# A change to a kernel

A Trainium2 kernel in raw Bass. Each change is traced through the code before it is run; then its result is given, and at the end why.

## The inputs

From the reference program:

~~~python
D_MODEL = 1024
BATCH = 1
SEQ = 512
DEPTH = 2
CHUNK = 64
QBLK = 128
POOL_WIDTH = D_MODEL
POOL_GROUPS = 4
POOL_GROUP = POOL_WIDTH // POOL_GROUPS
POOL_WINDOWS = (2, 4, 8, 16)
DIFF_QK_DIM = 128
DIFF_V_DIM = 2 * DIFF_QK_DIM
DIFF_HEADS = D_MODEL // DIFF_V_DIM
DIFF_QK_WIDTH = DIFF_HEADS * 2 * DIFF_QK_DIM
DIFF_V_WIDTH = DIFF_HEADS * DIFF_V_DIM
ROT_DIM = DIFF_QK_DIM // 4
ROPE_THETA = 500000.0
N_BRANCHES = 2
IN_WIDTH = POOL_WIDTH + 2 * DIFF_QK_WIDTH + DIFF_V_WIDTH + N_BRANCHES * D_MODEL
FFN_HIDDEN = -(-8 * D_MODEL // (3 * 256)) * 256
NORM_EPS = 1e-6
HEAD_DIM = 64
BRANCH_WIDTH = D_MODEL
N_BRANCH = 3
SSM_INNER = BRANCH_WIDTH
SSM_HEAD_DIM = 64
SSM_HEADS = SSM_INNER // SSM_HEAD_DIM
SSM_GROUPS = 4
SSM_HEADS_PER_GROUP = SSM_HEADS // SSM_GROUPS
SSM_STATE = 128
SSM_CONV_DIM = SSM_INNER + 2 * SSM_GROUPS * SSM_STATE
CONV_WIDTH = 4
SSD_CHUNK = 128
SWA_HEADS = BRANCH_WIDTH // HEAD_DIM
SWA_KV_HEADS = 4
SWA_GROUP = SWA_HEADS // SWA_KV_HEADS
def setup_inputs(seed=0):
    out = dict(first_inputs(seed))
    for name, value in second_inputs(seed + 1).items():
        if name != "x":
            out[name + "_2"] = value
    return out
def setup_inputs(seed=0):
    import zlib
    import numpy as np
    out = dict(_drawn_inputs(seed))
    spreads = {}
    factors = {'q_norm_g': 5.807,
     'k_norm_g': 5.933,
     'lam_k2': 4.165,
     'subln_g': 4.354,
     'pool_scale': 4.314,
     'norm2_g': 2.721,
     'conv_b_2': 41.787,
     'sinks_2': 64.0,
     'gate_bias_2': 15.19,
     'norm_w_2': 3.75,
     'd_skip_2': 64.0,
     'ssm_norm_w_2': 5.798,
     'f_bias_2': 64.0}
    for name, (base, spread) in spreads.items():
        noise = np.random.default_rng([zlib.crc32(name.encode()), seed]).standard_normal(out[name].shape)
        drawn = base * np.exp(spread * noise) if base else spread * noise
        out[name] = __import__('jax').numpy.asarray(drawn.astype(out[name].dtype))
    for name, factor in factors.items():
        out[name] = (out[name] * factor).astype(out[name].dtype)
    return out
~~~

## The kernel

This version passes the check below. Parts that the changes do not touch are left out, as marked.

~~~python
import math
from contextlib import ExitStack
import numpy as np
import concourse.bass as bass
from concourse import mybir
F32 = mybir.dt.float32
F32R = mybir.dt.float32r
I32 = mybir.dt.int32
ALU = mybir.AluOpType
ACT = mybir.ActivationFunctionType
AX = mybir.AxisListType
P = 128
D = 1024
S = 512
DEPTH = 2
KT = D // P
QB = S // P
# ... lines 18 to 37 left out
NEG = -1.0e30
# ... lines 39 to 75 left out
        self.engine, self.sem, self.apart, self.n, self.seen = engine, sem, apart, 0, 0
# ... lines 77 to 84 left out
    def done(self):
        self.engine.wait_ge(self.sem, self.n)
        self.seen = self.n
    def done_before(self, last):
        self.engine.wait_ge(self.sem, self.n - last)
def program(nc, weights, par1, par2, const, norm_gains, x_in, out, NWAVES=NWAVES):
    ctx = ExitStack()
    with ctx:
# ... lines 93 to 96 left out
        psum = ctx.enter_context(nc.psum_tensor("banks", [P, 8, S], F32))
        def bank(n, m=1):
# ... lines 99 to 110 left out
        causal = sb("causal", [P, P])
# ... lines 112 to 148 left out
        cols = sb("cols", [P, 2, QB, 16], F32, second)
        ends = sb("ends", [P, 3, QB, 16], F32, second)
        t3 = ExitStack()
        cbuf = sb("cbuf", [P, 4, 3 + S], F32, t3)
        xd2 = sb("xd2", [P, 3, 256], F32, t3)
        btok = sb("btok", [P, 3, P], F32, t3)
        cbs = sb("cbs", [P, S], F32, t3)
# ... lines 156 to 188 left out
        xdt = merged[:, 4:6, :].rearrange("p a n -> p (a n)").rearrange("p (c n) -> p c n", c=QB)
# ... lines 190 to 205 left out
        act_own, dve_own = sem("act_own"), sem("dve_own")
        s_proj = [sem(f"projected_{b}") for b in "abc"]
        sems = {}
        def s(name):
            if name not in sems:
                sems[name] = sem(name)
            return sems[name]
# ... lines 213 to 261 left out
        def _(pe):
# ... lines 263 to 266 left out
            def tile_product(dst, p, unit, hi, lo, ks, step=1, start=True, stop=True):
                for i, k in enumerate(ks):
                    w = slice((unit + i * step) * P, (unit + i * step + 1) * P)
                    last_k = i == len(ks) - 1
                    pe.matmul(dst, whi[p][:, w], hi[:, k, :], start=start and i == 0, stop=False)
                    pe.matmul(dst, whi[p][:, w], lo[:, k, :], start=False, stop=False)
                    mm = pe.matmul(dst, wlo[p][:, w], hi[:, k, :], start=False, stop=stop and last_k)
# ... lines 274 to 289 left out
            def filler(products):
                steps = [(dst, p, unit, k) for dst, p, unit in products for k in range(KT)]
                def fill(count):
                    for _ in range(count):
                        dst, p, unit, k = steps.pop(0)
                        mm = tile_product(dst, p, unit + k, xhi, xlo, [k], start=k == 0, stop=k == KT - 1)
                    return mm
                return fill
            def wave_s_blocks(p, blocks, between=None, ks=range(KT)):
                for b in blocks:
                    dst = psum[:, 2 + b // 2, (b % 2) * 256:(b % 2) * 256 + 256]
                    t = slice(b * P, (b + 1) * P)
                    for k in ks:
                        w = slice(k * 256, (k + 1) * 256)
                        pe.matmul(dst, xhi[:, k, t], whi[p][:, w], start=k == 0, stop=False)
                        pe.matmul(dst, xlo[:, k, t], whi[p][:, w], start=False, stop=False)
                        mm = pe.matmul(dst, xhi[:, k, t], wlo[p][:, w], start=False, stop=k == KT - 1)
# ... lines 307 to 309 left out
            def column_sums(dst, src, tiles):
                for b in range(QB):
                    for i, t in enumerate(tiles):
                        mm = pe.matmul(dst[:, b:b + 1], src[:, t, b * P:(b + 1) * P], ones[:, 0:1],
# ... lines 314 to 339 left out
            def output_waves(first, q, name, L, it, between=None, operand=(yhi, ylo)):
# ... lines 341 to 343 left out
                if between is not None:
# ... lines 345 to 352 left out
                    start_wave(first, q % 2)
# ... lines 354 to 358 left out
                    start_wave(first + 1, (q + 1) % 2)
# ... lines 360 to 362 left out
                for i in range(0 if between is None else 2, 4):
                    wave_t(first + i, (q + i) % 2, *operand, ready if i == 0 else None, last_first=i == 3)
# ... lines 365 to 367 left out
            with pe.Fori(0, DEPTH) as L:
# ... lines 369 to 395 left out
                def head(h, first):
# ... lines 397 to 399 left out
                    if not first:
                        outputs_read(it)
                    tile_product(bank(2), 1, 0, xhi, xlo, range(KT))
                    if not first:
                        tail(it - 1, 0)
                    tile_product(bank(3), 1, KT, xhi, xlo, range(KT)).then_inc(wave_done, 1)
                    if not first:
# ... lines 407 to 429 left out
                    def scores(u):
# ... lines 431 to 433 left out
                        dst = psum[:, 4 + u % 3, 0:(i + 1) * P]
                        pe.matmul(dst, qk[:, c, i * P:(i + 1) * P], qk[:, 2 + c, 0:(i + 1) * P], start=True, stop=True)\
# ... lines 436 to 443 left out
                    fill = filler([(bank(0), 0, 0), (bank(1), 0, KT)])
# ... lines 445 to 451 left out
                    fill(4)
# ... lines 453 to 455 left out
                    fill(4)
                    turn(2)
                    scores(7)
                    fill(5)
                    turn(3)
                    fill(2)
# ... lines 462 to 467 left out
                    fill(1).then_inc(wave_done, 1)
# ... lines 469 to 481 left out
                    start_wave(base + W_DOWN + i, p, banks=False)
                    for f in (4, 5, 0, 1, 2, 3, 6, 7) if stop else (4, 5, 6, 7, 2, 3, 0, 1):
                        if start and f == 2:
                            pe.wait_ge(drained[1], base + W_DOWN + 1)
                        if start and f == 0:
                            pe.wait_ge(drained[0], base + W_DOWN + 3)
                        for k2 in range(2):
                            w = slice((k2 * KT + f) * P, (k2 * KT + f + 1) * P)
                            pe.matmul(bank(f), whi[p][:, w], hhi[:, k0 + k2, :], start=start and k2 == 0, stop=False)
                            pe.matmul(bank(f), whi[p][:, w], hlo[:, k0 + k2, :], start=False, stop=False)
                            mm = pe.matmul(bank(f), wlo[p][:, w], hhi[:, k0 + k2, :], start=False,
                                           stop=stop and k2 == 1)
                        if stop and f in (5, 1, 3):
                            mm.then_inc(s("down_pair"), 1)
                    mm.then_inc(wave_done, 1)
                down(0, 1, 2, start=True)
                pe.wait_ge(s("hidden"), FT * (L + 1))
                apart(pe)
                with pe.Fori(0, 4) as j:
                    down(2 * j + 1, 0, 4 * j + 4)
                    down(2 * j + 2, 1, 4 * j + 6)
                down(9, 0, 20)
                down(10, 1, 0, stop=True)
            with pe.Fori(0, DEPTH) as L:
                base = L * N2 + DEPTH * N1
                raw_waves(L + 2 * DEPTH, base, 0, tiles(DOWN_ORDER),
                          {(0, 6): lambda: norm_sums(L + 2 * DEPTH, DOWN_ORDER), (1, 1): lambda: norm_spread(L + 2 * DEPTH)})
                def head_columns():
                    pe.wait_ge(s("head_rows"), L + 1)
                    pe.wait_ge(drained[0], base + W_SSM + 5)
                    apart(pe)
                    for a in range(2):
                        for c in range(QB):
                            src = (ya[0:16, 0, :] if a == 0 else cbs[0:16, :])[:, c * P:(c + 1) * P]
                            mm = pe.transpose(psum[:, 0, (a * QB + c) * 16:(a * QB + c + 1) * 16], src, ident[0:16, 0:16])
                    mm.then_inc(s("head_cols"), 1)
                def chunk_sums():
                    pe.wait_ge(s("cols_out"), L + 1)
                    pe.matmul(psum[:, 1, 0:64], cst[:, C_LAST:C_LAST + P], cols[:, 1, :, :].rearrange("p c h -> p (c h)"),
                              start=True, stop=True).then_inc(s("chunk_sums"), 1)
                def ssm_tail(it, step):
                    if step == 0:
                        pe.wait_ge(s("ya_added"), it + 1)
                        column_sums(psum[:, 4, 0:QB], dm, [0]).then_inc(s("ya_sums"), 1)
                    else:
                        pe.wait_ge(s("ya_diag"), it + 1)
                        pe.matmul(bank(5), ones, cbs[:, :], start=True, stop=True).then_inc(s("ya_spread"), 1)
                def ssm(g, first):
                    it = L * GROUPS + g
                    n = base + 4 * g + W_SSM
                    if not first:
                        start_wave(n, 1)
                        tile_product(bank(2), 1, 0, xhi, xlo, range(KT))
                        ssm_tail(it - 1, 0)
                        tile_product(bank(3), 1, KT, xhi, xlo, range(KT)).then_inc(wave_done, 1)
                        ssm_tail(it - 1, 1)
                    wave_t(n + 1, 0, xhi, xlo, normed(L + 2 * DEPTH) if first else None)
                    pe.wait_ge(s("ssm_ready"), it + 1)
                    start_wave(n + 2, 1)
                    tile_product(bank(2), 1, 0, xhi, xlo, range(KT))
                    fill = filler([(bank(3), 1, KT), (bank(0), 0, 0), (bank(1), 0, KT)])
                    fill(3)
                    if first:
                        head_columns()
                    fill(5).then_inc(wave_done, 1)
                    if first:
                        chunk_sums()
                    for t in range(3):
                        pe.wait_ge(s("conv"), 4 * it + t + 1)
                        for c in range(QB):
                            mm = pe.transpose(psum[:, 7 - t, c * P:(c + 1) * P], cv[:, t, c * P:(c + 1) * P], ident)
                        mm.then_inc(s("ssm_turned"), 1)
                    pe.wait_ge(s("conv"), 4 * it + 4)
                    for c in range(QB):
                        mm = pe.matmul(psum[:, 4, c * P:(c + 1) * P], cv[:, 2, c * P:(c + 1) * P], cv[:, 3, c * P:(c + 1) * P],
                                       start=True, stop=True)
                    mm.then_inc(s("ssm_turned"), 1)
                    start_wave(n + 3, 0)
                    fill(3)
                    pe.wait_ge(s("ssm_evac"), 2 * it + 2)
# ... lines 562 to 572 stand in the diff
                        if r >= 2:
                            pe.wait_ge(s("seg_read"), 16 * it + 4 * r - 4)
                        pe.matmul(bank(4 + r % 2), sel[:, r, :], cum[:, 0, :], start=True, stop=True).then_inc(s("seg"), 1)
                    def within(t):
                        if t == 0:
                            pe.wait_ge(s("hstate"), it + 1)
                        else:
                            pe.wait_ge(s("y_read"), 2 * it + 1)
                        pe.wait_ge(s("decayed"), 4 * it + 2 * t + 2)
                        for c in range(QB):
                            for h in range(2):
                                r = 2 * t + h
                                mm = pe.matmul(psum[64 * h:64 * h + 64, 6, c * P:(c + 1) * P], xdt[:, c, r * 64:(r + 1) * 64],
                                               dm[:, h, c * P:(c + 1) * P], start=True, stop=True)
                        mm.then_inc(s("y_within"), 1)
                    def across(t):
                        for c in range(1, QB):
# ... lines 590 to 598 stand in the diff
                    across(0)
                    fill(6)
                    within(1)
                    across(1)
                    fill(1).then_inc(wave_done, 1)
                ssm(0, True)
                with pe.Fori(1, GROUPS) as g:
                    ssm(g, False)
                start_wave(base + W_Q, 1)
                tile_product(bank(2), 1, 0, xhi, xlo, range(KT))
                ssm_tail((L + 1) * GROUPS - 1, 0)
                tile_product(bank(3), 1, KT, xhi, xlo, range(KT)).then_inc(wave_done, 1)
                ssm_tail((L + 1) * GROUPS - 1, 1)
                def projection(first, b, between=None):
                    def ready(k):
                        if k == KT - 2:
                            pe.wait_ge(s("y_split"), (3 * L + b + 1) * GROUPS)
                    for i in range(4):
                        wave_t(first + i, i % 2, yhi, ylo, ready if i == 0 else None)
                        if i == 2 and between is not None:
                            between()
                swa = base + W_SWA
                def swa_turn_v(g):
                    pe.wait_ge(s("swa_kv"), L * GROUPS + g + 1)
                    for b in range(QB):
                        mm = pe.matmul(psum[:, 7, b * 64:(b + 1) * 64], swa_kv[64:128, b, :],
                                       cst[64:128, C_ID + 64:C_ID + 128], start=True, stop=True)
                    mm.then_inc(s("swa_v"), 1)
                def swa_fill(i):
                    w, kind, _, half = SWA_HALVES[i]
                    n, p, dst = swa + w, w % 2, bank(swa_bank(i))
                    if half == 0:
                        start_wave(n, p, banks=False)
                    if i < 2:
                        pe.wait_ge(drained[0], swa + 4)
                    elif i < 4:
                        pe.wait_ge(drained[1], swa + 4)
                    else:
                        q, count = swa_drained(i - 2)
                        pe.wait_ge(drained[q], swa + count)
                    mm = tile_product(dst, p, half * KT, xhi, xlo, range(KT))
                    mm.then_inc(wave_done if kind == "kv" or half else s("swa_half"), 1)
                def swa_scores(k):
                    g, m = divmod(k, SWA_PAIRS)
                    if m == 0:
                        pe.wait_ge(s("swa_roped"), 3 * (L * GROUPS + g) + 3)
                    if k:
                        pe.wait_ge(s("swa_probs"), 2 * SWA_STEPS * L + 2 * k)
                    r, hf = swa_unit(2 * k)
                    q = swa_q[g % 2]
                    for b in range(2):
                        blk = 2 * hf + b
                        k0 = max(blk - 1, 0) * P
                        for h in range(2):
                            o = 64 * h
                            mm = pe.matmul(psum[:, 4 + h, b * 256 + (0 if blk else P):(b + 1) * 256],
                                           q[o:o + 64, r // 2, blk * P:(blk + 1) * P], q[o:o + 64, 2, k0:(blk + 1) * P],
                                           start=True, stop=True)
                            if b:
                                mm.then_inc(s("swa_scores"), 1)
                def swa_turn(u):
                    pe.wait_ge(s("swa_weights"), 2 * SWA_STEPS * L + u + 1)
                    if u >= 2:
                        pe.wait_ge(s("swa_pt"), 2 * SWA_STEPS * L + u - 1)
                    for j in range(0 if swa_unit(u)[1] else 1, 4):
                        mm = pe.transpose(psum[:, 6 + u % 2, j * P:(j + 1) * P], pr2[:, u % 2, j * P:(j + 1) * P], ident)
                    mm.then_inc(s("swa_turned"), 1)
                def swa_output(k):
                    g, m = divmod(k, SWA_PAIRS)
                    r, hf = swa_unit(2 * k)
                    if m == 0:
                        pe.wait_ge(s("swa_read"), L * GROUPS + g + 1)
                        pe.wait_ge(s("swa_v_out"), L * GROUPS + g + 1)
                    pe.wait_ge(s("swa_pt"), 2 * SWA_STEPS * L + 2 * k + 2)
                    for b in range(2):
                        blk = 2 * hf + b
                        before = [a for a in range(2) if blk - 1 + a >= 0]
                        for a in before:
                            for h in range(2):
                                mm = pe.matmul(psum[64 * h:64 * h + 64, r // 2, blk * P:(blk + 1) * P],
# ... lines 679 to 783 left out
        def _(act):
            own = Steps(act, act_own, apart)
            def copy_hi(dst, src, name):
                act.activation(dst, src, ACT.Copy).then_inc(s(name), 1)
            def z_high(it, t):
                act.activation(xhi[:, t, :], x[:, t, :], ACT.Copy, scale=gains[:, bass.ds(KT * it + t, 1)])\
# ... lines 790 to 821 left out
            with act.Fori(0, DEPTH) as L:
# ... lines 823 to 844 left out
                with act.Fori(0, HEADS1) as h:
# ... lines 846 to 888 left out
                    copy_hi(yhi[:, bass.ds(2 * h, 2), :], merged[:, bass.ds(2 * h, 2), :], "merged_hi")
# ... lines 890 to 910 left out
            with act.Fori(0, DEPTH) as L:
# ... lines 912 to 942 left out
                def sums_hi():
                    act.wait_ge(s("head_rows"), L + 1)
                    apart(act)
                    for row in range(2):
                        r = slice(32 * row, 32 * row + 16)
                        act.activation(cum[r, row, :], cbs[r, :], ACT.Copy).then_inc(s("sums_hi"), 1)
                def end_decays():
                    act.wait_ge(s("chunk_sums"), L + 1)
                    act.wait_ge(s("end_gaps"), 2 * L + 1)
                    own(act.activation(ends[:, 0, :, :], ends[:, 0, :, :], ACT.Exp))
                    own(act.activation(ends[:, 1, :, :], psum[:, 1, 0:64].rearrange("p (c h) -> p c h", c=QB), ACT.Exp))
                    own.done()
                    act.nop().then_inc(s("end_decays"), 1)
                def gate(n, p, first_bank, dst, tile, name):
                    act.wait_ge(wave_done, n + 1)
                    own.begin()
                    for f in range(2):
                        own(act.activation(dst(f), bank(first_bank + f), ACT.Tanh, scale=0.5, bias=par[:, tile(f)]))
# ... lines 961 to 963 left out
                def ssm(g, first):
# ... lines 965 to 973 left out
                    if first:
# ... lines 975 to 987 left out
                    if first:
                        end_decays()
                    act.wait_ge(s("ssm_turned"), 4 * it + 3)
                    act.activation(btok[:, :, :], psum[:, 5, 0:3 * P].rearrange("p (c n) -> p c n", c=3), ACT.Copy)\
                       .then_inc(s("ssm_evac"), 1)
                    act.wait_ge(s("decay_rows"), it + 1)
                    act.activation(ea[:, :, :], bank(4, 2), ACT.Exp).then_inc(s("decay_out"), 1)
                    for r in range(4):
# ... lines 996 to 998 left out
                        for c in range(QB):
                            act.activation(dm[:, r % 2, c * P:(c + 1) * P], psum[:, 4 + r % 2, c * P:(c + 1) * P], ACT.Relu,
                                           scale=-1.0, bias=cols[:, 1, c, bass.ds(4 * g + r, 1)]).then_inc(s("seg_read"), 1)
# ... lines 1002 to 1009 left out
                    gate(n + 3, 0, 0, lambda f: sg[:, bass.ds(2 * g + f, 1), :], lambda f: bass.ds(2 * g + f + R_GB, 1), "gate_a")
                    act.wait_ge(s("ya_normed"), it + 1)
                    copy_hi(yhi[:, bass.ds(2 * g, 2), :], ya[:, :, :], "ya_hi")
# ... lines 1013 to 1036 left out
                def swa_kv_out(g, src):
                    own.begin()
                    own(act.activation(swa_kv[64:128, :, :], src[64:128, :].rearrange("p (c n) -> p c n", c=QB), ACT.Copy))
                    for half in range(2):
                        own(act.activation(swa_q[g % 2][64 * half:64 * half + 64, 2, :], src[0:64, :], ACT.Copy))
                    if g:
                        act.wait_ge(s("swa_roped"), 3 * (L * GROUPS + g) - 2)
                    for c in range(4):
                        source = 32 * (1 - c % 2)
                        own(act.activation(rot_k[32 * c:32 * c + 32, :], src[source:source + 32, :], ACT.Copy))
# ... lines 1047 to 1061 left out
                def swa_q_out(g, half, b):
# ... lines 1063 to 1066 left out
                    src = bank(b) if g else swa_q[0][:, half, :]
                    for c in range(4):
                        source = 32 * (c ^ 1)
                        own(act.activation(swa_rot(g, half)[32 * c:32 * c + 32, :], src[source:source + 32, :], ACT.Copy))
# ... lines 1071 to 1150 left out
                def half_out(w, half):
# ... lines 1152 to 1156 left out
                    src = bank(2 + half)
                    g, kind = divmod(w, 4)
                    to = (g + 1) % 2
                    if kind == 0 and g < GROUPS:
                        act.activation(fox_y[g % 2][:, half, :], src, ACT.Tanh, scale=0.5).then_inc(s("fox_z"), 1)
                    elif w >= 4 * GROUPS - 3:
                        f = 2 * (w - 4 * GROUPS + 3) + half
                        act.activation(sg[:, f, :], src, ACT.Tanh, scale=0.5, bias=par[:, R_GB + 16 + f:R_GB + 17 + f])\
                           .then_inc(drained[p], 1)
                    elif kind == 3:
                        act.activation(fox_v[to][:, 2 * half:2 * half + 2, :], src.rearrange("p (b n) -> p b n", b=2), ACT.Copy)\
                           .then_inc(drained[p], 1)
                    else:
                        act.activation(fox_q[to][:, 2 * kind - 2 + half, :], src, ACT.Copy).then_inc(drained[p], 1)
# ... lines 1171 to 1193 left out
        def _(dve):
# ... lines 1195 to 1210 left out
            def diagonals(dst, root):
                return dve.tensor_tensor(dst.rearrange("p (b t) -> p b t", t=P),
                                         ident[:, None, :].to_broadcast([P, QB, P]),
                                         root[:, :, None].to_broadcast([P, QB, P]), ALU.mult)
            def z_low(it, i, t):
                dve.wait_ge(s("z_hi"), KT * it + i + 1)
                dve.scalar_tensor_tensor(xlo[:, t, :], x[:, t, :], gains[:, bass.ds(KT * it + t, 1)],
                                         xhi[:, t, :].bitcast(F32), ALU.mult, ALU.subtract).then_inc(s("z_split"), 1)
            def raw_norm(it, between, early=None):
# ... lines 1220 to 1230 left out
                for t in range(KT):
                    if t >= 2:
                        dve.wait_ge(s("norm_split"), KT * it + t - 1)
                    dve.scalar_tensor_tensor(bank(6 + t % 2), x[:, t, :], gains[:, bass.ds(KT * it + t, 1)], bank(5),
# ... lines 1235 to 1250 left out
            def accumulate(it, j, order):
                first, t = order[0], tiles(order)[j + 1]
                if j:
                    dve.wait_ge(s("norm_added"), 7 * it + j)
                dve.tensor_tensor(merged[:, first, :], merged[:, first, :], merged[:, t, :], ALU.add)\
# ... lines 1256 to 1260 left out
            for first in drained:
                dve.sem_inc(first, 2)
            for first in (s("x_out"), s("x_out2"), s("pool_taken"), s("swa_read"), s("fox_read")):
                dve.sem_inc(first, 1)
# ... lines 1265 to 1273 left out
            dve.tensor_scalar(causal[:, :], mask_in, 0.0, None, ALU.is_ge).then_inc(s_setup, 1)
            with dve.Fori(0, DEPTH) as L:
                base = L * N1
                def first_pool():
                    dve.wait_ge(wave_done, base + 1)
                    dve.wait_ge(s("pool_taken"), 4 * L + 1)
                    dve.tensor_tensor(pb[0][:, :, 16:], bank(0, 2), spread[:, None, :].to_broadcast([P, 2, S]), ALU.mult)\
                       .then_inc(drained[0], 2)
                def first_gate():
                    dve.wait_ge(wave_done, base + 2)
                    own(dve.tensor_tensor(sg[:, 0:2, :], bank(2, 2), spread[:, None, :].to_broadcast([P, 2, S]), ALU.mult))
# ... lines 1285 to 1298 left out
                for g in range(4):
                    dve.wait_ge(drained[0], base + 2 * g + 4)
                    src = pb[0]
                    for k in range(g + 1):
                        dst = pb[1 + k % 2]
                        own(dve.tensor_tensor(dst[:, :, 16:], src[:, :, 16:], src[:, :, 16 - 2 ** k:16 + S - 2 ** k], ALU.add))
                        own.done()
                        src = dst
                    own(dve.scalar_tensor_tensor(ppool[:, :, :], src[:, :, 16:], 0.5 ** (g + 1), pb[0][:, :, 16:],
                                                 ALU.mult, ALU.subtract))
                    own(dve.tensor_tensor(pfix[:, :, :], src[:, :, 16:32],
                                          cst[:, None, C_ICNT + 16 * g:C_ICNT + 16 * g + 16].to_broadcast([P, 2, 16]),
# ... lines 1311 to 1342 left out
                with dve.Fori(0, HEADS1) as h:
# ... lines 1344 to 1346 left out
                    tab = [rot[0:64, a:a + 1, :].to_broadcast([64, 2, S]) for a in range(2)]
# ... lines 1348 to 1406 left out
                    own(dve.tensor_tensor(merged[:, bass.ds(2 * h, 2), :], merged[:, bass.ds(2 * h, 2), :], at[:, 2:4, :], ALU.add))
                    own.done()
                    dve.nop().then_inc(s("head_done"), 1)
                    t = bass.ds(2 * h, 2)
# ... lines 1411 to 1413 left out
                def residual(first, q, it, output, order):
                    for i, t in enumerate(order):
# ... lines 1416 to 1422 left out
                        dve.wait_ge(wave_done, first + i + 1)
# ... lines 1424 to 1497 left out
            own(dve.tensor_scalar(cum[:, :, :].rearrange("p a (b n) -> p (a b) n", b=2),
                                  cst[:, None, 0:256].to_broadcast([P, 4, 256]), 0.0, None, ALU.mult))
            own.done()
            with dve.Fori(0, DEPTH) as L:
# ... lines 1502 to 1508 left out
                def head_sums():
# ... lines 1510 to 1515 left out
                    own(dve.tensor_tensor_scan(cbs[0:48, :], keep, rates, 0.0, ALU.mult, ALU.add))
                    own.done()
                    dve.nop().then_inc(s("head_rows"), 1)
                def head_columns():
                    dve.wait_ge(s("head_cols"), L + 1)
                    own(dve.tensor_copy(cols[:, :, :, :].rearrange("p a c h -> p (a c h)"), psum[:, 0, 0:128]))
# ... lines 1522 to 1531 left out
                def sums_lo():
                    dve.wait_ge(s("sums_hi"), 2 * (L + 1))
                    hi, lo = (cum[0:16, 0, :], cum[32:48, 1, :]), (cum[32:48, 0, :], cum[0:16, 1, :])
                    for a, row in enumerate((cbs[0:16, :], cbs[32:48, :])):
                        own(dve.tensor_tensor(lo[a], row, hi[a].bitcast(F32), ALU.subtract))
                    own.done()
                    dve.nop().then_inc(s("end_gaps"), 1)
                def chunk_gaps():
                    dve.wait_ge(s("chunk_sums"), L + 1)
                    own(dve.tensor_tensor(ends[:, 0, :, :], psum[:, 1, 0:64].rearrange("p (c h) -> p c h", c=QB),
                                          cols[:, 1, :, :], ALU.subtract))
                    own.done()
                    dve.nop().then_inc(s("end_gaps"), 1)
                def chunk_ends():
                    dve.wait_ge(s("end_decays"), L + 1)
                    own(dve.tensor_tensor(ends[:, 2, :, :], ends[:, 0, :, :], cols[:, 0, :, :], ALU.mult))
                    own.done()
                def pick(g):
                    picked = cst[:, bass.ds(4 * g + C_SEL, 4), None]
                    own(dve.tensor_copy(sel[:, :, :], picked.to_broadcast([P, 4, P])))
                    own(dve.tensor_copy(selp[:, :].rearrange("p (h n) -> p h n", h=4), picked.to_broadcast([P, 4, 64])))
                def early():
                    layer_setup()
                    pick(0)
                    own.done()
                raw_norm(L + 2 * DEPTH, {0: first_heads}, early)
                dve.wait_ge(wave_done, base + 2)
                dve.tensor_tensor(cbuf[:, 0:2, 3:], bank(2, 2), spread[:, None, :].to_broadcast([P, 2, S]), ALU.mult)\
                   .then_inc(drained[1], 2)
                dve.wait_ge(drained[1], base + W_SSM + 3)
                dve.nop().then_inc(s("ssm_ready"), 1)
                def split_y(y, name, it, g):
                    dve.wait_ge(s(name + "_hi"), it + 1)
                    dve.tensor_tensor(ylo[:, bass.ds(2 * g, 2), :], y[:, :, :], yhi[:, bass.ds(2 * g, 2), :].bitcast(F32),
                                      ALU.subtract).then_inc(s("y_split"), 1)
                def ssm(g, first):
                    it = L * GROUPS + g
                    n = base + 4 * g + W_SSM
                    own.begin()
                    if not first:
                        pick(g)
                        own.done()
                        dve.nop().then_inc(s("ssm_ready"), 1)
                    first_group = first
                    def conv_pair(first, between):
                        taps = range(first, first + 2)
                        tile = lambda t: 2 * g + t if t < 2 else g + (8 if t == 2 else 12)
                        cw = lambda t, k: par[:, bass.ds(4 * tile(t) + (R_CW + k), 1)]
                        dve.wait_ge(drained[1 - first // 2], n + 3 + first)
                        for t in taps[1:2 - first // 2] if first_group else taps:
                            own(dve.tensor_scalar(conv_bank(t), cbuf[:, t, 3:3 + S], cw(t, 3), par[:, bass.ds(tile(t) + R_CB, 1)],
                                                  ALU.mult, ALU.add))
                        if first_group:
                            dve.wait_ge(s("conv_init"), 3 * L + first + 1)
                        between(0)
                        for k in (2, 1, 0):
                            for i, t in enumerate(taps):
                                if not (first_group and k == 2):
                                    own.done_before(1 if k or i == 0 else 0)
                                elif i == 1:
                                    own.done_before(1 if first == 0 else 0)
                                ins = dve.scalar_tensor_tensor(conv_bank(t), cbuf[:, t, k:k + S], cw(t, k), conv_bank(t),
                                                               ALU.mult, ALU.add)
                                if k:
                                    own(ins)
                                else:
                                    ins.then_inc(s("conv_sum"), 1)
                            between(3 - k)
                        own.done()
                    def silu(t):
                        dve.wait_ge(s("conv_tanh"), 4 * it + t + 1)
                        dve.scalar_tensor_tensor(cv[:, t, :], cbuf[:, t, 3:], 1.0, conv_bank(t), ALU.add, ALU.mult)\
                           .then_inc(s("conv"), 1)
                    conv_pair(0, lambda step: None)
                    if first:
                        silu(0)
                        silu(1)
                        head_sums()
                        conv_pair(2, lambda step: head_columns() if step == 2 else None)
                    else:
# ... lines 1612 to 1630 stand in the diff
                                                  psum[:, 7 - t, 0:c * P].rearrange("p (c h n) -> p c h n", c=c, h=2),
                                                  heads(a, c, t), ALU.mult))
                    own.done()
                    dve.nop().then_inc(s("xdt"), 1)
                    dve.wait_ge(s("states"), it + 1)
                    for c in (1, 2):
                        before = psum[:, 6, 0:256] if c == 1 else hst[:, 1, :]
                        own(dve.tensor_tensor(hst[:, c, :].rearrange("p (h n) -> p h n", h=4),
                                              before.rearrange("p (h n) -> p h n", h=4),
                                              ends[:, 1, c, bass.ds(4 * g, 4)][:, :, None].to_broadcast([P, 4, 64]), ALU.mult))
                        own.done()
                        src = psum[:, 6, 256:512] if c == 1 else psum[:, 7, 0:256]
                        own(dve.tensor_tensor(hst[:, c, :], hst[:, c, :], src, ALU.add))
                        if c == 1:
                            own(dve.tensor_copy(hst[:, 0, :], psum[:, 6, 0:256]))
                            own.done_before(1)
                    own.done()
                    dve.nop().then_inc(s("hstate"), 1)
                    def decay(r):
                        dve.wait_ge(s("seg_exp"), 4 * it + r + 1)
                        if r == 0:
                            dve.wait_ge(s("ssm_evac"), 2 * it + 2)
                        dve.tensor_tensor(dm[:, r % 2, :], dm[:, r % 2, :], cbs[:, :], ALU.mult).then_inc(s("decayed"), 1)
                    def output(t):
                        dve.wait_ge(s("y_across"), 2 * it + t + 1)
                        own(dve.scalar_tensor_tensor(ya[:, t, :], cv[:, t, :], par[:, bass.ds(2 * g + t + R_DSK, 1)],
                                                     bank(6), ALU.mult, ALU.add))
                        own(dve.tensor_tensor(ea[:, t, P:], ea[:, t, P:], psum[:, 7, P:], ALU.mult))
                        own.done()
                        own(dve.tensor_tensor(ya[:, t, P:], ya[:, t, P:], ea[:, t, P:], ALU.add))
                        own.done()
                        dve.nop().then_inc(s("y_read"), 1)
                    decay(0)
                    decay(1)
                    dve.wait_ge(s("ya_z"), it + 1)
                    own(dve.scalar_tensor_tensor(zs, zs, 1.0, bank(2, 2), ALU.add, ALU.mult))
                    own.done()
                    dve.nop().then_inc(drained[1], 2)
                    output(0)
                    decay(2)
                    decay(3)
                    output(1)
                    own(dve.scalar_tensor_tensor(ya[:, :, :], zs, 0.5, ya[:, :, :], ALU.mult, ALU.mult))
                    own.done()
                    dve.nop().then_inc(s("ya_gated"), 1)
                    dve.wait_ge(s("ya_squared"), it + 1)
                    dve.tensor_tensor(dm[:, 0, :], dm[:, 0, :], dm[:, 1, :], ALU.add).then_inc(s("ya_added"), 1)
                    dve.wait_ge(s("ya_sums"), it + 1)
                    root = rsqrt(4, QB, 1.0 / 256)
                    diagonals(cbs[:, :], root).then_inc(s("ya_diag"), 1)
                    dve.wait_ge(s("ya_spread"), it + 1)
                    for t in range(2):
                        own(dve.scalar_tensor_tensor(ya[:, t, :], ya[:, t, :], par[:, bass.ds(2 * g + t + R_SN, 1)], bank(5),
                                                     ALU.mult, ALU.mult))
                    own.done()
                    dve.nop().then_inc(s("ya_normed"), 1)
                    split_y(ya, "ya", it, g)
                ssm(0, True)
                with dve.Fori(1, GROUPS) as g:
                    ssm(g, False)
                def project(first, b, gates, tmp):
                    with dve.Fori(0, 2) as j:
                        for p in range(2):
                            own.begin()
                            t = bass.ds(4 * j + 2 * p, 2)
                            dve.wait_ge(wave_done, first + 2 * j + p + 1)
                            own(dve.scalar_tensor_tensor(tmp, sg[:, t, :], 1.0, bank(2 * p, 2), ALU.add, ALU.mult))
                            own.done()
                            dve.nop().then_inc(drained[p], 2)
                            if b == 0:
                                own(dve.tensor_scalar(merged[:, t, :], tmp, 0.5, None, ALU.mult))
                            else:
                                own(dve.scalar_tensor_tensor(merged[:, t, :], tmp, 0.5, merged[:, t, :], ALU.mult, ALU.add))
                            own.done()
                    dve.nop().then_inc(s_proj[b], 1)
                swa = base + W_SWA
                def swa_rope(g, piece):
                    q = swa_q[g % 2][:, 2 if piece == 0 else piece - 1, :]
                    turned = rot_k if piece == 0 else swa_rot(g, piece - 1)
                    dve.wait_ge(s("swa_rotated"), 3 * (L * GROUPS + g) + piece + 1)
                    own(dve.tensor_tensor(turned, turned, rot[:, 1, :], ALU.mult))
                    own(dve.tensor_tensor(q, q, rot[:, 0, :], ALU.mult))
                    own.done()
                    dve.tensor_tensor(q, q, turned, ALU.add).then_inc(s("swa_roped"), 1)
                def swa_maxima(u):
# ... lines 1716 to 1902 left out
def pack2(i, d):
# ... lines 1904 to 1910 left out
    heads = np.zeros((D, P), np.float32)
    heads[:, 0:16], heads[:, 32:48] = part(3072, 16), part(8720, 16)
    waves = [features_out(np.concatenate([heads, kv(0)], 1))]
# ... lines 1914 to 1968 left out
def consts():
# ... lines 1970 to 1979 left out
    causal = np.where(row >= col, 0, NEG)
    c[:, C_WM1 + S - P:C_WM1 + S] = np.where(row // 64 >= col // 64, 0, NEG)
    c[:, C_WM2 + S - P:C_WM2 + S] = causal
    c[:, C_WM2 + WM_SWA:C_WM2 + WM_SWA + 2 * P] = np.concatenate([np.where(col > row, 0, NEG), causal], 1)
# ... lines 1984 to 2016 left out
~~~

## The check

Each version is built for the chip and then run in the instruction-level simulator with its race detector on. The run must end, and the outputs must be finite and agree with the reference within bounds. A version can fail by a data race, a semaphore race, a deadlock, NaN or inf, wrong values, a read of memory that it has not written, or a refusal by the build. The simulator fills memory that was never written with NaN and refuses most reads of bytes that still belong to an earlier tile.

## Change 1, to the kernel above

~~~diff
--- before.py
+++ after.py
@@ -562,11 +562,6 @@
                     for t in range(2):
                         mm = pe.matmul(bank(4 + t), selp[:, t * P:(t + 1) * P], cum[:, 0, :], start=True, stop=True)
                     mm.then_inc(s("decay_rows"), 1)
-                    pe.wait_ge(s("xdt"), it + 1)
-                    for c in range(3):
-                        mm = pe.matmul(psum[:, 6 + c // 2, (c % 2) * 256:(c % 2) * 256 + 256], btok[:, c, :], xd2[:, c, :],
-                                       start=True, stop=True)
-                    mm.then_inc(s("states"), 1)
                     def rows(r):
                         if r == 0:
                             pe.wait_ge(s("decay_out"), it + 1)
@@ -590,9 +585,23 @@
                             mm = pe.matmul(psum[:, 7, c * P:(c + 1) * P], hst[:, c - 1, t * P:(t + 1) * P],
                                            cv[:, 3, c * P:(c + 1) * P], start=True, stop=True)
                         mm.then_inc(s("y_across"), 1)
-                    rows(0)
-                    rows(1)
-                    fill(6)
+                    def chunk_states():
+                        pe.wait_ge(s("xdt"), it + 1)
+                        for c in range(3):
+                            mm = pe.matmul(psum[:, 6 + c // 2, (c % 2) * 256:(c % 2) * 256 + 256], btok[:, c, :], xd2[:, c, :],
+                                           start=True, stop=True)
+                        mm.then_inc(s("states"), 1)
+                    if first:
+                        fill(2)
+                        rows(0)
+                        rows(1)
+                        chunk_states()
+                        fill(4)
+                    else:
+                        chunk_states()
+                        rows(0)
+                        rows(1)
+                        fill(6)
                     rows(2)
                     rows(3)
                     within(0)
@@ -1612,19 +1621,22 @@
                         conv_pair(2, lambda step: silu(step) if step < 2 else None)
                     silu(2)
                     silu(3)
+                    def masked():
+                        dve.wait_ge(s("ssm_turned"), 4 * it + 4)
+                        dve.tensor_tensor(cbs[:, :].rearrange("p (c n) -> p c n", c=QB),
+                                          psum[:, 4, :].rearrange("p (c n) -> p c n", c=QB),
+                                          causal[:, None, :].to_broadcast([P, QB, P]), ALU.mult).then_inc(s("ssm_evac"), 1)
                     if first:
                         chunk_gaps()
                         sums_lo()
+                        masked()
                         chunk_ends()
                     def heads(a, c, t):
                         src = cols[:, 0, 0:c, bass.ds(4 * g + 2 * t, 2)] if a == 0 else ends[:, 2, 0:c, bass.ds(4 * g + 2 * t, 2)]
                         return src[:, :, :, None].to_broadcast([P, c, 2, 64])
                     for t in range(2):
-                        if t:
-                            dve.wait_ge(s("ssm_turned"), 4 * it + 4)
-                            dve.tensor_tensor(cbs[:, :].rearrange("p (c n) -> p c n", c=QB),
-                                              psum[:, 4, :].rearrange("p (c n) -> p c n", c=QB),
-                                              causal[:, None, :].to_broadcast([P, QB, P]), ALU.mult).then_inc(s("ssm_evac"), 1)
+                        if t and not first:
+                            masked()
                         dve.wait_ge(s("ssm_turned"), 4 * it + t + 1)
                         for a, dst, c in ((0, xdt, QB), (1, xd2, 3)):
                             own(dve.tensor_tensor(dst[:, 0:c, t * P:(t + 1) * P].rearrange("p c (h n) -> p c h n", h=2),
~~~

### Trace

1. Hunks in order.
 - PE, main path: the states block (wait `xdt`, three matmuls into banks 6 and 7, inc `states`) leaves its place after `decay_rows`.
 - PE, later: it returns as `chunk_states()`. With `first`, the order is `fill(2)`, `rows(0)`, `rows(1)`, `chunk_states()`, `fill(4)`. Otherwise it is `chunk_states()`, `rows(0)`, `rows(1)`, `fill(6)`.
 - DVE: the masked product (wait `ssm_turned` 4*it+4, read bank 4 and `causal`, write `cbs`, inc `ssm_evac`) becomes `masked()`. With `first` it runs between `sums_lo()` and `chunk_ends()`; otherwise it stays at t = 1.

2. The path that is not first. PE issues `decay_rows`, then the states, `rows(0)`, `rows(1)`, `fill(6)`, as before. The definitions of `rows`, `within` and `across` issue nothing. DVE calls `masked()` at t = 1 before the same `ssm_turned` wait. This path is unchanged.

3. Filler arithmetic. `filler([(bank(3),1,KT),(bank(0),0,0),(bank(1),0,KT)])` holds 24 steps. `fill(3)` and `fill(5)` use 8, all on bank 3. Then first uses 3+2+4+6+1 = 16, and the other path 3+6+6+1 = 16. The list ends exactly, and the last `fill(1)` carries `wave_done`.

4. Is bank 1 overwritten before its `chunk_sums` data is read? Readers are DVE `chunk_gaps` and ACT `end_decays` (`psum[:, 1, 0:64]`). In the first group steps 8 to 15 fill bank 0 and steps 16 to 23 fill bank 1. After `start_wave(n + 3, 0)`, `fill(3)` takes bank 0 k = 0..2 and the new `fill(2)` takes k = 3, 4. `fill(4)` takes k = 5, 6, 7 and then bank 1 k = 0. That first touch follows the PE wait on `xdt` in `chunk_states`. DVE raises `xdt` after `chunk_ends`, which waited `end_decays` L+1, which ACT raises after `own.done()` on both exps. `chunk_gaps` finished with its own `own.done()`. Both readers are finished, so the split 2 + 4 stays clear of bank 1.

5. Does bank 0 still hold head columns? `fill(3)` on bank 0 is where it was. PE reached it after `chunk_sums`, which waits `cols_out`. The added `fill(2)` only continues the same accumulation with `start` false. Other-bank matmuls between these steps do not clear bank 0's bits, since the Trainium skill's PSUM page limits the clear to the written bank.

6. Is `cum` complete when PE reads it for `decay_rows` and `rows`? Hi halves come from ACT `sums_hi`, lo halves from DVE `sums_lo`. PE's only printed guard is `wait_ge(ssm_evac, 2 * it + 2)`. The count 2 needs ACT's `btok` increment and the DVE masked increment. The new `masked()` stands after `sums_lo()`, whose `own.done()` waits for both subtractions, and which itself waited `sums_hi` 2(L+1). The moved increment still implies both halves. `sel` and `selp` come from `pick(0)`, earlier still.

7. Does `masked()` overwrite `cbs` too soon? `cbs` held the head rows. Readers are PE transposes in `head_columns` (DVE waited `head_cols`), ACT `sums_hi` (waited by `sums_lo`), and `sums_lo` itself (closed by `own.done()`). The printed `chunk_gaps` and `chunk_ends` do not touch `cbs`. The later reader `decay(r)` waits `ssm_evac` 2*it+2 at r = 0, so the same-engine read-after-write has a semaphore. No reader is left behind.

8. Can the earlier `ssm_turned` wait deadlock? With it = 0, DVE waits for 4. PE needs `conv` 1, 2, 3, 4, all from silus issued before `chunk_gaps`, plus `cols_out` from the DVE head columns. PE has no wait on `end_decays` or `xdt` before the fourth `ssm_turned`. ACT waits `end_gaps` 2L+1, supplied by `chunk_gaps` before `masked()`. DVE then passes to `chunk_ends`, supplied by ACT. No cycle appears.

9. The PE waits after the move. `rows(0)` waits `decay_out`; ACT raises it after `decay_rows`, already issued, and `btok`. `chunk_states` waits `xdt`, whose DVE inputs are `ssm_turned` 1, 2 and 4, `cols` and `ends`. None needs `rows` or `states`. `rows(2)` waits `seg_read` 16*it+4, four ACT relus of r = 0, fed by `rows(0)`. `within(0)` waits `hstate`, which needs `states`, issued earlier on PE.

10. PSUM overlap. `rows(0)` and `rows(1)` write banks 4 and 5 while DVE may still read the transposes in 7 and 6. Bank 4 was read by `masked()` and bank 5 by the `btok` copy, both covered by `ssm_evac`; the `ea` exp of banks 4 and 5 is covered by `decay_out`. The states write 6 and 7 only after `xdt`. ACT relus read 4 and 5 while PE writes 6 and 7. No bank is shared, so the collision described in the Trainium skill's PSUM page does not arise. `btok` has landed by `ssm_evac`, and is not overwritten before the next group's transposes.

11. What order is lost? ACT writes of `dm[:, 0]` and `dm[:, 1]` can now run before `xdt`, beside DVE's products into `xdt`, `xd2`. The printed products read PSUM, `cols` and `ends`, and write `merged[:, 4:6]` and `xd2`. The relu reads `cols[:, 1]`, which DVE only reads there. Could `dm` share bytes with those? Its allocation is left out; nothing printed shows such an alias. For r = 2 ACT's guard is in left-out lines, but r = 2 on PE comes after the states as before.

12. Semaphore ambiguity: `ssm_evac` has two writers, and printed waits ask for the full 2*it+2. ACT's increment for the next group needs that group's transposes, far beyond these waits. `end_gaps` increments stay in DVE order, each after a done.

13. Weighing. The riskiest new access is the `cbs` write in the early `masked()`, together with its earlier `ssm_evac` increment; `own.done()` in `sums_lo` closes both. The bank 1 filler is closed by the `xdt` wait. Only an unseen alias of `dm` remains open. The forecast is a pass.

Verdict before the run: it passes the check (chance of passing: 90 in 100).

### Result

The version passed the check.

## Why change 1 passed

A near version failed with a data race:

~~~text
PsumBankConflict: PSUM bank conflict (core 0): DVE READ(banks) and the earlier PE WRITE(banks) both use PSUM bank 7, partitions 0-31, and nothing orders them: the earlier instruction is PE instruction #6986 and engine DVE is only synchronized with PE instructions through #6972.
Prior Instruction I-2715 :  PE Matmult out=[dt.float32@banks_set+3584:[[4096, 128], [1, 256]]] in=[dt.float32@xd2_set+512:[[768, 128], [1, 256]], dt.float32@btok_set+256:[[384, 128], [1, 128]]] start_tensor_calc=True stop_tensor_calc=True tile_size=(128, 128) tile_position=(0, 0)  update:S[states]++1
[cut]
~~~

From that version to this one (the hunks that bear on the fault; one other is left out):

~~~diff
--- before.py
+++ after.py
@@ -563,9 +563,4 @@
                         mm = pe.matmul(bank(4 + t), selp[:, t * P:(t + 1) * P], cum[:, 0, :], start=True, stop=True)
                     mm.then_inc(s("decay_rows"), 1)
-                    pe.wait_ge(s("xd2"), it + 1)
-                    for c in range(3):
-                        mm = pe.matmul(psum[:, 6 + c // 2, (c % 2) * 256:(c % 2) * 256 + 256], btok[:, c, :], xd2[:, c, :],
-                                       start=True, stop=True)
-                    mm.then_inc(s("states"), 1)
                     def rows(r):
                         if r == 0:
@@ -592,7 +586,21 @@
                                            cv[:, 3, c * P:(c + 1) * P], start=True, stop=True)
                         mm.then_inc(s("y_across"), 1)
-                    rows(0)
-                    rows(1)
-                    fill(6)
+                    def chunk_states():
+                        pe.wait_ge(s("xdt"), it + 1)
+                        for c in range(3):
+                            mm = pe.matmul(psum[:, 6 + c // 2, (c % 2) * 256:(c % 2) * 256 + 256], btok[:, c, :], xd2[:, c, :],
+                                           start=True, stop=True)
+                        mm.then_inc(s("states"), 1)
+                    if first:
+                        fill(2)
+                        rows(0)
+                        rows(1)
+                        chunk_states()
+                        fill(4)
+                    else:
+                        chunk_states()
+                        rows(0)
+                        rows(1)
+                        fill(6)
                     rows(2)
                     rows(3)
@@ -1614,12 +1622,4 @@
                     silu(2)
                     silu(3)
-                    def heads(a, c, t):
-                        src = cols[:, 0, 0:c, bass.ds(4 * g + 2 * t, 2)] if a == 0 else ends[:, 2, 0:c, bass.ds(4 * g + 2 * t, 2)]
-                        return src[:, :, :, None].to_broadcast([P, c, 2, 64])
-                    def turned(a, dst, c, t):
-                        dve.wait_ge(s("ssm_turned"), 4 * it + t + 1)
-                        own(dve.tensor_tensor(dst[:, 0:c, t * P:(t + 1) * P].rearrange("p c (h n) -> p c h n", h=2),
-                                              psum[:, 7 - t, 0:c * P].rearrange("p (c h n) -> p c h n", c=c, h=2),
-                                              heads(a, c, t), ALU.mult))
                     def masked():
                         dve.wait_ge(s("ssm_turned"), 4 * it + 4)
@@ -1632,12 +1632,15 @@
                         masked()
                         chunk_ends()
+                    def heads(a, c, t):
+                        src = cols[:, 0, 0:c, bass.ds(4 * g + 2 * t, 2)] if a == 0 else ends[:, 2, 0:c, bass.ds(4 * g + 2 * t, 2)]
+                        return src[:, :, :, None].to_broadcast([P, c, 2, 64])
                     for t in range(2):
-                        turned(1, xd2, 3, t)
-                        if not (first or t):
+                        if t and not first:
                             masked()
-                    own.done()
-                    dve.nop().then_inc(s("xd2"), 1)
-                    for t in range(2):
-                        turned(0, xdt, QB, t)
+                        dve.wait_ge(s("ssm_turned"), 4 * it + t + 1)
+                        for a, dst, c in ((0, xdt, QB), (1, xd2, 3)):
+                            own(dve.tensor_tensor(dst[:, 0:c, t * P:(t + 1) * P].rearrange("p c (h n) -> p c h n", h=2),
+                                                  psum[:, 7 - t, 0:c * P].rearrange("p (c h n) -> p c h n", c=c, h=2),
+                                                  heads(a, c, t), ALU.mult))
                     own.done()
                     dve.nop().then_inc(s("xdt"), 1)
~~~

The fragile place is PSUM banks 6 and 7. The transposes for t = 0 and t = 1 lie in `psum[:, 7 - t, ...]`. DVE reads each twice, for `xdt` and for `xd2`. The states matmuls then overwrite bank 6 (c = 0, 1) and columns 0 to 255 of bank 7 (c = 2).

This version moves those matmuls but keeps `pe.wait_ge(s("xdt"), it + 1)` before them. DVE raises `xdt` only after all four products and `own.done()`, so every read of the transposes has finished.

The near version waited on `xd2`, raised after the two `xd2` products, while the two `turned(0, xdt, QB, t)` products were still to come. Its message names the c = 2 matmul: offset 3584 = 7 * 512, reading `xd2_set+512` and `btok_set+256`, PE instruction #6986. DVE was synchronized with PE only through #6972. The DVE instruction is not named. It is likely the `xdt` product for t = 0, since the later `hst` read of bank 7 waits for `states`.

The deciding rule is in the message: one bank and quadrant (here bank 7, partitions 0-31) used by two engines needs an order between them. The Trainium skill's PSUM page supports it for one bank and quadrant. The parent kernel had the same `xdt` wait. A chip run of the near version is not run. It could collide, or read states in place of transposes.

The trace in hindsight. The forecast was right. Step 10 decided it: "The states write 6 and 7 only after `xdt`", though it did not spell out that `own.done()` after four products stands behind `xdt`. Step 13 ranked the early `cbs` write above this place, which the near run shows to be the fragile one.
Step 6 calls the `ssm_evac` wait "PE's only printed guard". `rows(0)` also waits `decay_out` at it + 1, but ACT raises that only after `decay_rows`, so it adds nothing for `cum`. The step's conclusion stands.
The recount agrees: 8 + 16 = 24 filler steps, and bank 1 is first touched by the last step of `fill(4)`. Step 11 left a `dm` alias open, resting on left-out allocation lines. The pass reports no such race in the simulator, but does not print the allocation.

To carry over. When matmuls that overwrite a PSUM bank are moved, or their wait is changed, list every read of the bank's old contents and check that the awaited semaphore is raised after the last of them completes.
